# A change to a kernel

A Trainium2 kernel in raw Bass. Each change is traced through the code before it is run; then its result is given, and at the end why.

## The inputs

From the reference program:

~~~python
D_MODEL = 1024
BATCH = 1
SEQ = 256
DEPTH = 2
HEAD_DIM = 64
N_HEADS = D_MODEL // HEAD_DIM
D_FF = 4 * D_MODEL
DECAY_LORA = 64
AAA_LORA = 64
GATE_LORA = 160
N_SHIFT_MIX = 6
BLOCK_Q = 128
N_A_LAYERS = DEPTH // 2
N_B_LAYERS = DEPTH - N_A_LAYERS
NORM_EPS = 1e-6
GN_EPS = 64e-5
N_MIXERS = 2
NEG = -1e30
D_FF_2 = 4 * D_MODEL
RET_HEADS = 4
RET_DK = D_MODEL // RET_HEADS
RET_DV = 2 * RET_DK
RET_CHUNK = 128
RET_THETA = 10000.0
RET_IN = 2 * RET_HEADS * RET_DK + 2 * RET_HEADS * RET_DV
MOBA_HEADS = 8
MOBA_DH = D_MODEL // MOBA_HEADS
MOBA_BLOCK = 256
MOBA_TOPK = 3
MOBA_QCHUNK = 8
ROPE_THETA = 500000.0
ROPE_DIM = MOBA_DH // 4
MOBA_IN = 3 * MOBA_HEADS * MOBA_DH
_drawn_inputs = setup_inputs
def setup_inputs(seed=0):
    out = dict(first_inputs(seed))
    for name, value in second_inputs(seed + 1).items():
        if name != "x":
            out[name + "_2"] = value
    return out
def setup_inputs(seed=0):
    import zlib
    import numpy as np
    out = dict(_drawn_inputs(seed))
    spreads = {}
    factors = {'rwkv_w1': 8.0,
     'rwkv_w2': 8.0,
     'rwkv_a0': 2.977,
     'rwkv_a1': 3.052,
     'rwkv_a2': 3.171,
     'rwkv_k_k': 4.025,
     'rwkv_lnx_w': 2.787,
     'rwkv_lnx_b': 5.155,
     'kv_norm_g': 2.99,
     'k_norm_g': 5.84,
     'attn_norm_g': 5.918,
     'q_norm_g': 6.089,
     'ln_mlp_post_1_2': 2.787,
     'ln_mix_post_1_2': 2.904}
    for name, (base, spread) in spreads.items():
        noise = np.random.default_rng([zlib.crc32(name.encode()), seed]).standard_normal(out[name].shape)
        drawn = base * np.exp(spread * noise) if base else spread * noise
        out[name] = __import__('jax').numpy.asarray(drawn.astype(out[name].dtype))
    for name, factor in factors.items():
        out[name] = (out[name] * factor).astype(out[name].dtype)
    return out
~~~

## The kernel

This version passes the check below. Parts that the changes do not touch are left out, as marked.

~~~python
from contextlib import ExitStack
import numpy as np
import concourse.bass as bass
from concourse import mybir
F32 = mybir.dt.float32
F32R = mybir.dt.float32r
ACT = mybir.ActivationFunctionType
ALU = mybir.AluOpType
AXX = mybir.AxisListType.X
P = 128
D = 1024
T = 256
FF = 4096
MT = T // P
KT = D // P
RAW_RING, SPLIT_RING = 4, 2
# ... lines 17 to 22 stand in the diff
ROPE = 32
NORM_EPS, GN_EPS = 1e-6, 64e-5
NEG = -1e30
GEMMS = [("k", 8, 2), ("v", 8, 2), ("r", 8, 2), ("rwo", 8, 2), ("mlp0", 0, 0),
# ... lines 27 to 29 left out
READER = {"r": "act", "k": "act", "v": "act", "rwo": "sum", "fk": "act", "fv": "act", "fq": "act",
# ... lines 31 to 50 left out
U0, CHUNK0, READ_COUNT, UNITS = plan()
# ... lines 52 to 55 left out
TURNS = [("rwkv", "rwkv_norm_g", 8, True, 0), ("rwo", None, 8, False, 0), ("mlp0", "mlp_norm_g0", 8, True, 0),
# ... lines 57 to 74 left out
FEEDS = ("rwo", "mlp0", "kv", "attn", "mlp1", "ret", "mlp2", "moba", "mlp3")
def turn_bank(name, b):
    return (6, 7, 4, 5)[b] if name in FEEDS else 4 + b % 4
def constants():
    f = np.float32
    i = np.arange(P)
    c = {"ident": np.eye(P, dtype=f)}
# ... lines 82 to 94 stand in the diff
    c["head_spread"] = (i[:, None] == (32 * (h // 2 % 4) + 2 * (h // 8) + h % 2)[None, :]).astype(f)
    c["head_blocks"] = (i[:, None] // HD == i[None, :] // HD).astype(f)
    c["ones_row"] = np.ones((1, KT * T), f)
    causal = np.where(i[:, None] >= i[None, :], 0.0, NEG).astype(f)
    c["causal"] = np.concatenate([causal, np.zeros((P, P), f), causal], 1)
    h = np.arange(RET_H, dtype=f)
    lg = np.log(1.0 - 2.0 ** (-5.0 - h.astype(np.float64)))
    t = np.arange(T)
# ... lines 103 to 117 left out
CONST_KEEP = ["ident", "pair_masks", "scan_masks", "head_window", "head_blocks", "causal"]
def build(nc, a, out):
    with ExitStack() as ctx:
        def sb(name, shape, dt=F32):
            return ctx.enter_context(nc.sbuf_tensor(name, shape, dt))
        def sem(name):
            return ctx.enter_context(nc.semaphore(name))
# ... lines 125 to 131 left out
        keep = {n: sb(f"c_{n}", list(a[n].shape)) for n in CONST_KEEP if n != "causal"}
        ident = keep["ident"]
# ... lines 134 to 139 left out
        psum = [ctx.enter_context(nc.psum_tensor(f"bank{i}", [P, 512], F32)) for i in range(8)]
        def at(off, *dims):
            n = int(np.prod(dims))
            assert off + n <= NA, (off, dims)
            v = arena[:, off:off + n]
            names = "abcd"[:len(dims)]
            if len(dims) == 1:
                return v
            return v.rearrange(f"p ({' '.join(names)}) -> p {' '.join(names)}", **dict(zip(names, dims)))
# ... lines 149 to 160 left out
        bonus = small[:, 32:64]
# ... lines 162 to 177 left out
        E1, E2 = at(8240, KT * 2, LW), at(0, KT * 2, LW)
        kkT, sqT, rn = at(10496, KT, T), at(12544, KT, T), at(22784, T)
# ... lines 180 to 186 stand in the diff
        KB = at(9264, 4, P)
        KKSQ = at(14592, KT, T)
# ... lines 189 to 191 left out
        BONUS = raw[:, 2].rearrange("p k (a t) -> p (k a) t", a=2)
# ... lines 193 to 218 left out
        raw_landed = [sem(f"raw_landed{i}") for i in range(RAW_RING)]
        hi_done, lo_done, unit_used = sem("hi_done"), sem("lo_done"), sem("unit_used")
        acc_read = {"act": sem("acc_read_act"), "dve": sem("acc_read_dve")}
        spread_in = sem("spread_in")
        x_in = [sem(f"x_in{i}") for i in range(4)]
        ident_in, const_in, vecs_in, lora_in = sem("ident_in"), sem("const_in"), sem("vecs_in"), sem("lora_in")
        lnrow_in, fox_in, ret_in, moba_in = sem("lnrow_in"), sem("fox_in"), sem("ret_in"), sem("moba_in")
        post_in, out_done = sem("post_in"), sem("out_done")
        ss_done, ms_done, sd_done, rstd_done, xn_ready = (sem(n) for n in (
            "ss_done", "ms_done", "sd_done", "rstd_done", "xn_ready"))
        xn_act = sem("xn_act")
        turned, turned_hi, turned_lo, hT_ready = sem("turned"), sem("turned_hi"), sem("turned_lo"), sem("hT_ready")
        residual, eps_ready = sem("residual"), sem("eps_ready")
        row_ready, half_done = sem("row_ready"), sem("half_done")
        pss_done, pms_done, psd_done, ptmp_done = (sem(n) for n in (
            "pss_done", "pms_done", "psd_done", "ptmp_done"))
        up_done, up_low, up_sum, square_done, h_hi, h_lo = (sem(n) for n in (
            "up_done", "up_low", "up_sum", "square_done", "h_hi", "h_lo"))
        dve_step, pool_step = sem("dve_step"), sem("pool_step")
        first_mixed, first_hi, first_lo, mixed, mix_hi, mix_lo, lora1, lora1_act, lora2, lora2_read = (sem(n) for n in (
            "first_mixed", "first_hi", "first_lo", "mixed", "mix_hi", "mix_lo", "lora1", "lora1_act", "lora2", "lora2_read"))
        lw_ready, centred, exps_ready, sq_ready, sums_ready, sums_ms, sums_sd, rn_ready, rn_spread, spread_read = (
            sem(n) for n in ("lw_ready", "centred", "exps_ready", "sq_ready", "sums_ready", "sums_ms", "sums_sd",
                             "rn_ready", "rn_spread", "spread_read"))
        bonus_prod, bonus_sum, bonus_read, prepared, rho_ready, scale_ready = (sem(n) for n in (
            "bonus_prod", "bonus_sum", "bonus_read", "prepared", "rho_ready", "scale_ready"))
# ... lines 245 to 253 stand in the diff
                "keys_turned", "keys_ready", "state_prod", "state_ready"))
        kappa_ready, cleared = sem("kappa_ready"), sem("cleared")
        y_centred, y_squared, gn_ms, gn_sd, y_done, gate_ready = (sem(n) for n in (
            "y_centred", "y_squared", "gn_ms", "gn_sd", "y_done", "gate_ready"))
        wf_hi, wf_lo, f_prod, f_z, f_abs, f_ln, negc_ready, zeroed, bias_in = (sem(n) for n in (
            "wf_hi", "wf_lo", "f_prod", "f_z", "f_abs", "f_ln", "negc_ready", "zeroed", "bias_in"))
        logits, masked, maxed, expd, e_turned, pt_ready, av_prod, att_out = (sem(n) for n in (
            "logits", "masked", "maxed", "expd", "e_turned", "pt_ready", "av_prod", "att_out"))
        rope_swapped, rope_cos, roped = sem("rope_swapped"), sem("rope_cos"), sem("roped")
        rotated, scores, decayed, ret_prod, ret_ss, ret_ms, ret_sd, ret_out = (sem(n) for n in (
            "rotated", "scores", "decayed", "ret_prod", "ret_ss", "ret_ms", "ret_sd", "ret_out"))
        block = ctx.enter_context(nc.Block())
# ... lines 266 to 268 left out
        def _(sp):
# ... lines 270 to 278 left out
            sp.dma_start(ident[:, :], a["ident"]).then_inc(ident_in, 16)
# ... lines 280 to 285 left out
            for n in CONST_KEEP[1:-1]:
                sp.dma_start(keep[n][:, :], a[n]).then_inc(const_in, 16)
# ... lines 288 to 307 left out
        def _(act):
            done = [0]
            def hi_unit(u):
# ... lines 311 to 313 left out
                act.activation(whi[:, u % SPLIT_RING], raw[:, u % RAW_RING], ACT.Copy).then_inc(hi_done, 1)
# ... lines 315 to 331 left out
            def norm_first():
# ... lines 333 to 336 left out
                for f in range(2):
                    s = slice(f * UN, (f + 1) * UN)
                    act.activation(XN[:, 1, s], X[:, 1, s], ACT.Copy, scale=norm_rstd[:, 1:2]).then_inc(xn_act, 1)
            def fetch(func):
                act.activation(small[:, 0:1], eps_col, func)
            def turn_hi(name, banks=None):
                i = TI[name]
                _, g, kt, _, half = TURNS[i]
# ... lines 345 to 371 left out
            def by_token(dst, func=ACT.Copy):
                return lambda n, j, b: act.activation(dst[:, j, n * UN:(n + 1) * UN], b[:, :], func,
                                                      scale=norm_rstd[:, j:j + 1])
# ... lines 375 to 433 left out
            def attention(a0, heads, L, E, PT, name):
                for h in range(heads + 1):
                    if h < heads:
# ... lines 437 to 439 left out
                        for m in range(MT):
                            c0, c1 = (0, P) if m == 0 else (P, 3 * P)
# ... lines 442 to 447 left out
                    if h >= 1:
# ... lines 449 to 452 left out
                        act.activation(PT[:, g % 2], psum[2 + g % 2][:, 0:384], ACT.Copy).then_inc(pt_ready, 1)
# ... lines 454 to 463 left out
            for b in range(4):
# ... lines 465 to 467 left out
                act.activation(XH[:, 2 * b:2 * b + 2], XM[0][:, 2 * b:2 * b + 2], ACT.Copy).then_inc(first_hi, 1)
            def mix_to_hi(order, half):
                act.wait_ge(mixed, order)
                act.activation(XH[:, half * KT:(half + 1) * KT], XM[order % 2], ACT.Copy).then_inc(mix_hi, 1)
# ... lines 472 to 479 left out
            act.activation(ta[0:LORA, :], psum[5][0:LORA, 0:T], ACT.Copy).then_inc(lora1_act, 1)
# ... lines 481 to 485 left out
            for q, (dst, bias) in enumerate(((sT, "w0"), (aT, "a0"))):
# ... lines 487 to 492 left out
                if q == 0:
                    act.wait_ge(lora2_read, 4)
                    act.wait_ge(mix_lo, 2)
                    act.activation(lwT, sT, ACT.Copy, scale=-float(np.exp(-0.5))).then_inc(lw_ready, 1)
# ... lines 497 to 499 left out
            act.activation(E2, Lx, ACT.Exp, scale=-1.0).then_inc(exps_ready, 1)
# ... lines 501 to 504 left out
            for b in range(4):
                act.wait_ge(lora2, 8 + b + 1)
                act.activation(G[:, b // 2, (b % 2) * UN:(b % 2 + 1) * UN], psum[4 + b][:, :], ACT.Copy)\
# ... lines 508 to 512 left out
            def corner(c):
                for f in range(2):
# ... lines 515 to 520 stand in the diff
            def group_norm(r):
                act.wait_ge(y_centred, r + 1)
                act.activation(YQ, Y[:, r // 2, (r % 2) * UN:(r % 2 + 1) * UN], ACT.Square).then_inc(y_squared, 1)
                act.wait_ge(gn_ms, r + 1)
                act.activation(gn_var, gn_var, ACT.Sqrt).then_inc(gn_sd, 1)
# ... lines 526 to 545 stand in the diff
                    act.activation(SR[g % 2], psum[4][:, 0:256], ACT.Copy, scale=-1.0).then_inc(rhs_ready, 1)
                    if c == 0:
                        act.wait_ge(keys_turned, g + 1)
                        act.activation(KB, psum[6][:, :].rearrange("p (h s) -> p h s", h=4), ACT.Copy)\
                            .then_inc(keys_ready, 1)
                    act.wait_ge(sa_prod, G_ + 1)
                    act.activation(SA[g % 2], psum[4][:, 256:512], ACT.Copy).then_inc(sa_ready, 1)
                    if c and g == 3:
# ... lines 554 to 559 stand in the diff
            hi_upto(U0["rwo"] + 4 + 1)
            turn_hi("mlp0", (0, 1))
            hi_upto(U0["rwo"] + 4 + 2)
# ... lines 563 to 587 left out
            act.activation(WFH, wf.rearrange("p k n -> p (k n)"), ACT.Copy).then_inc(wf_hi, 1)
# ... lines 589 to 593 left out
            act.activation(fl[0:NH, :], fl[0:NH, :], ACT.Exp, scale=-1.0).then_inc(f_abs, 1)
            act.wait_ge(f_abs, 2)
            act.activation(fl[0:NH, :], fl[0:NH, :], ACT.Ln, bias=1.0).then_inc(f_ln, 1)
# ... lines 597 to 663 left out
        def _(dve):
            done = [0]
            steps = [0]
            def step(ins):
                steps[0] += 1
                ins.then_inc(dve_step, 1)
                dve.wait_ge(dve_step, steps[0])
# ... lines 671 to 674 left out
            def lo_upto(n):
                while done[0] < min(n, UNITS):
                    lo_unit(done[0])
                    done[0] += 1
# ... lines 679 to 704 left out
            def turn_lo(name, banks=None):
                i = TI[name]
                _, g, kt, _, half = TURNS[i]
# ... lines 708 to 815 left out
            def attention(a0, heads, scale, L, CAUSAL, dh, O, name):
                per = 512 // (MT * dh)
                for h in range(heads + 4):
                    if h < heads:
# ... lines 820 to 822 left out
                        dve.scalar_tensor_tensor(L[:, h % 2], psum[h % 2][:, 0:384], scale, CAUSAL,
                                                 ALU.mult, ALU.add).then_inc(masked, 1)
                        dve.wait_ge(masked, a0 + h + 1)
                        for m in range(MT):
                            c0, c1 = (0, P) if m == 0 else (P, 3 * P)
# ... lines 828 to 848 left out
            def mix_to_lo(j, order, half):
                dve.wait_ge(mix_hi, j)
                s = slice(half * KT, (half + 1) * KT)
                dve.tensor_tensor(XL[:, s], XM[order % 2], XH[:, s].bitcast(F32), ALU.subtract).then_inc(mix_lo, 1)
            def first_to_lo(b):
                dve.wait_ge(first_hi, b + 1)
                s = slice(2 * b, 2 * b + 2)
                dve.tensor_tensor(XL[:, s], XM[0][:, s], XH[:, s].bitcast(F32), ALU.subtract).then_inc(first_lo, 1)
# ... lines 857 to 895 left out
            dve.tensor_tensor(Lx, Lx, mids.broadcast_to((P, 2 * KT, LW)), ALU.subtract).then_inc(centred, 1)
# ... lines 897 to 908 left out
            dve.scalar_tensor_tensor(kT, sqT, 1.0, kT, ALU.add, ALU.mult).then_inc(prepared, 1)
# ... lines 910 to 920 left out
            b16 = BE.rearrange("p k (c t) -> p (k c) t", c=2)
            step(dve.tensor_tensor(aT, kkT, aT, ALU.mult))
            dve.tensor_tensor(b16, b16, E2[:, :, 1:LW], ALU.mult).then_inc(prepared, 1)
# ... lines 924 to 955 stand in the diff
                    dve.wait_ge(y_prod, G_ - 1)
                if c == 0 and g < 2:
                    dve.wait_ge(cleared, g + 1)
                for h in range(4):
                    dve.wait_ge(pair_prod, 4 * G_ + h + 1)
                    b = psum[h][:, 0:3 * P].rearrange("p (b t) -> p b t", b=3)
                    for rows, ts in ((slice(0, HD), slice(0, HD)), (slice(0, P), slice(HD, P))):
                        ins = dve.tensor_tensor(M2[g % 2][rows, h, :, ts], b[rows, :, ts], pm[rows, :, ts], ALU.mult)
                    ins.then_inc(pair_masked, 1)
            def state(g):
                dve.wait_ge(state_prod, g + 1)
                for pp in range(2):
                    p = 2 * g + pp
                    dve.scalar_tensor_tensor(S0[:, p], psum[7][:, pp * P:(pp + 1) * P], state_scale[:, p:p + 1],
                                             keep["head_blocks"][:, :], ALU.mult, ALU.mult).then_inc(state_ready, 1)
            def group_norm(r, part):
                y2 = Y[:, r // 2, (r % 2) * UN:(r % 2 + 1) * UN]
                y = y2.rearrange("p (h d) -> p h d", h=8)
                if part == 0:
                    dve.wait_ge(y_ready, 2 * r + 2)
                    step(dve.tensor_reduce(gn_mean, y, AXX, ALU.add))
                    step(dve.tensor_scalar(gn_mean, gn_mean, 1.0 / HD, None, ALU.mult))
                elif part == 1:
                    dve.tensor_tensor(y, y, gn_mean.unsqueeze(2).broadcast_to((P, 8, HD)), ALU.subtract)\
                        .then_inc(y_centred, 1)
                elif part == 2:
                    dve.wait_ge(y_squared, r + 1)
                    step(dve.tensor_reduce(gn_var, YQ.rearrange("p (h d) -> p h d", h=8), AXX, ALU.add))
                    dve.tensor_scalar(gn_var, gn_var, 1.0 / HD, GN_EPS, ALU.mult, ALU.add).then_inc(gn_ms, 1)
                elif part == 3:
                    dve.wait_ge(gn_sd, r + 1)
                    step(dve.reciprocal(gn_var, gn_var))
                    step(dve.tensor_tensor(y, y, gn_var.unsqueeze(2).broadcast_to((P, 8, HD)), ALU.mult))
                elif part == 4:
                    dve.wait_ge(gate_ready, r + 1)
                    step(dve.tensor_tensor(y2, y2, G[:, r // 2, (r % 2) * UN:(r % 2 + 1) * UN], ALU.mult))
                else:
                    dve.tensor_tensor(y2, y2, V[:, r // 2, (r % 2) * UN:(r % 2 + 1) * UN], ALU.add)\
                        .then_inc(y_done, 1)
            def first_work(i):
                if i < 2:
                    dve.wait_ge(acc_read["act"], READ_COUNT[CHUNK0["r"] + i][1])
                    q = slice(i * KT, (i + 1) * KT)
                    dve.tensor_tensor(AR[:, q, 1], r16[:, q], E1[:, q, 1:LW], ALU.mult).then_inc(rho_ready, 1)
                elif i == 2:
                    dve.wait_ge(rho_ready, 2)
                    dve.wait_ge(kappa_ready, 1)
                    dve.wait_ge(lo_done, U0["rwo"])
                    for p in range(KT):
                        ins = dve.scalar_tensor_tensor(BONUS[:, p].rearrange("p (c t) -> p c t", c=2),
# ... lines 1006 to 1030 stand in the diff
                group_norm(3, part)
            turn_lo("rwo", (0, 1))
            for part in range(3, 6):
                group_norm(3, part)
            turn_lo("rwo", (2, 3))
            residual_chunks("rwo", "mlp0")
# ... lines 1037 to 1047 left out
            dve.tensor_tensor(WFL, wf.rearrange("p k n -> p (k n)"), WFH.bitcast(F32), ALU.subtract).then_inc(wf_lo, 1)
# ... lines 1049 to 1065 left out
            dve.tensor_scalar(fz[0:NH, :], fz[0:NH, :], fbias[0:NH, :], None, ALU.add).then_inc(f_z, 1)
# ... lines 1067 to 1082 left out
            dve.tensor_scalar(negc[0:NH, :], fc[0:NH, :], -8.0, None, ALU.mult).then_inc(negc_ready, 1)
# ... lines 1084 to 1097 left out
            for i, (name, dst) in enumerate((("rq", rQ), ("rk", rK))):
                for n in range(2):
# ... lines 1100 to 1103 left out
                    for j in range(2):
# ... lines 1105 to 1111 left out
                        dve.tensor_tensor(dst[:, h, 1], rB[s][:, 0], rA[s][:, 1], ALU.add).then_inc(rotated, 1)
# ... lines 1113 to 1123 left out
            def head_norm(h):
                dve.wait_ge(ret_ss, 2 * h + 2)
                s = ret_sums[:, 2 * h:2 * h + 2]
                dve.tensor_scalar(s, s, 1.0 / RET_DV, NORM_EPS, ALU.mult, ALU.add).then_inc(ret_ms, 1)
# ... lines 1128 to 1169 left out
            def rope(i, name, src, b):
# ... lines 1171 to 1178 left out
                dve.tensor_tensor(x, mTMP[0:ROPE], mTMP2[0:ROPE], ALU.add).then_inc(roped, 1)
# ... lines 1180 to 1197 left out
        @block.gpsimd
        def _(pool):
            pool.wait_ge(const_in, 16 * (len(CONST_KEEP) - 2))
            pool.wait_ge(lora2, 12)
            pool.dma_start(SPREAD.rearrange("p k f -> p (k f)"), a["head_spread"]).then_inc(spread_in, 16)
            pool.wait_ge(prepared, 2)
# ... lines 1204 to 1216 stand in the diff
                v, gt = V[:, c, cols], G[:, c, cols]
                v3 = v.rearrange("p (h d) -> p h d", h=8)
                bs = bonus[:, c * NH + (r % 2) * 8:c * NH + (r % 2) * 8 + 8]
# ... lines 1220 to 1222 left out
                pool.tensor_tensor(v3, v3, bs.unsqueeze(2).broadcast_to((P, 8, HD)), ALU.mult).then_inc(pool_step, 1)
                pool.wait_ge(pool_step, n + 1)
                pool.tensor_tensor(v, v, LNROW[:, 1, cols], ALU.add).then_inc(pool_step, 1)
# ... lines 1226 to 1228 left out
                pool.tensor_tensor(gt, gt, LNROW[:, 0, cols], ALU.mult).then_inc(gate_ready, 1)
            first_turn(0)
            pool.wait_ge(rho_ready, 2)
            pool.memset(M2[0][HD:P, :, :, 0:HD].rearrange("p h b t -> p (h b) t"), 0.0).then_inc(cleared, 1)
# ... lines 1233 to 1239 stand in the diff
            for r in range(4):
# ... lines 1241 to 1243 left out
            pool.dma_start(fbias[0:NH, :], a["f_bias"]).then_inc(fox_in, 16)
# ... lines 1245 to 1268 left out
        def _(pe):
# ... lines 1270 to 1356 left out
            def mlp(i, after):
                b, name, t0 = U0[f"mlp{i}"], f"mlp{i}", 4 * MLP_STEPS * i
                def up(u, j, kg):
                    pe.wait_ge(lo_done, u + 1)
                    for f in range(UK):
                        t = 4 * j + f
                        bank = psum[up_bank(t)]
# ... lines 1364 to 1415 left out
            def head_spread(i, r):
                pe.wait_ge(rn_ready, i + 1)
                pe.wait_ge(spread_in, 16 if i == 0 else 32)
                for p in range(KT):
                    q, j = p // 4, p % 4
                    rows = slice(32 * j, 32 * j + 32)
# ... lines 1422 to 1425 left out
            def attention(a0, heads, dh, q_of, k_of, E, PT, V_, name, O):
                per = 512 // (MT * dh)
                def head_logits(h):
                    if h >= 2:
                        pe.wait_ge(masked, a0 + h - 1)
                    for m in range(MT):
                        c0, n = (0, P) if m == 0 else (P, T)
# ... lines 1433 to 1518 left out
            def half_tiles(c, f, blk):
                rows, ts = slice(f * HD, (f + 1) * HD), slice(c * P + blk * HD, c * P + (blk + 1) * HD)
                return rows, ts, slice(blk * HD, (blk + 1) * HD)
            def prepare(c):
# ... lines 1523 to 1526 left out
                else:
                    pe.wait_ge(sa_ready, 4)
                    pe.wait_ge(y_ready, 4)
                    pe.wait_ge(keys_ready, 4)
                    pe.wait_ge(state_ready, 8)
# ... lines 1532 to 1545 stand in the diff
                        ins = pe.matmul(psum[f][0:HD, p * HD:(p + 1) * HD], BE[rows, p, ts], AR[rows, 2 * p + c, 0, HD:P],
                                        start=(p == 0), stop=(p == KT - 1))
# ... lines 1548 to 1560 stand in the diff
                    pe.wait_ge(pair_masked, 4 * G_)
                for pp in range(2):
                    p = 2 * g + pp
                    for s, src in enumerate((kT, BE)):
                        for f in range(2):
                            rows = slice(f * HD, (f + 1) * HD)
# ... lines 1567 to 1570 left out
                            else:
                                pe.matmul(b[:, 2 * P:3 * P], w, AR[rows, 2 * p + c, 1], start=False, stop=True)\
                                    .then_inc(pair_prod, 1)
            def carried(c, g, bank, which):
                for pp in range(2):
                    p = 2 * g + pp
                    pe.matmul(psum[bank][:, pp * P:(pp + 1) * P], AR[:, 2 * p + c, which], S0[:, p],
                              start=(pp == 0), stop=False)
# ... lines 1579 to 1587 stand in the diff
                            pe.wait_ge(corner_ready, 2 * c + f + 1)
                            if c == 0 and f == 0:
# ... lines 1590 to 1630 stand in the diff
                    pe.wait_ge(pair_masked, 4 * G_ + 4)
                    if G_:
# ... lines 1633 to 1671 left out
                        ins = pe.matmul(psum[5][:, h * HD:(h + 1) * HD], M2[g % 2][:, h, 2],
                                        SA[g % 2][:, h * HD:(h + 1) * HD], start=False, stop=(h == 3))
# ... lines 1674 to 1679 stand in the diff
                            o = psum[7][:, pp * P:(pp + 1) * P]
                            pe.matmul(o, KB[:, pp], SA[g % 2][:, pp * P:(pp + 1) * P], start=(pp == 0), stop=False)
# ... lines 1682 to 1685 left out
            turn("rwo", Y, (0, 1))
# ... lines 1687 to 1705 left out
            for k in range(KT):
                cols = slice(k * NH, (k + 1) * NH)
                pe.matmul(psum[5][0:NH, :], WFH[:, cols], XHL[:, k].rearrange("p h t -> p (h t)"), start=(k == 0), stop=False)
                pe.matmul(psum[5][0:NH, 0:T], WFL[:, cols], XH[:, k], start=False, stop=(k == KT - 1))
            spread_row(norm_rstd, 6, 0, NH).then_inc(f_prod, 1)
# ... lines 1711 to 1803 left out
def laid_out(i):
# ... lines 1805 to 1814 left out
    rows = {"lnx_w": f["rwkv_lnx_w"][0], "lnx_b": f["rwkv_lnx_b"][0]}
# ... lines 1816 to 1822 left out
    cols = np.arange(D).reshape(RET_H, P, 2).transpose(0, 2, 1).reshape(-1)
# ... lines 1824 to 1846 left out
~~~

## The check

Each version is built for the chip and then run in the instruction-level simulator with its race detector on. The run must end, and the outputs must be finite and agree with the reference within bounds. A version can fail by a data race, a semaphore race, a deadlock, NaN or inf, wrong values, a read of memory that it has not written, or a refusal by the build. The simulator fills memory that was never written with NaN and refuses most reads of bytes that still belong to an earlier tile. The race detector takes semaphore waits and drains, with what follows from them, as order. Queue order serves between TensorE's matmuls and transposes, except in the row-tile case below; on another engine it does not order a compute instruction's write after an earlier compute instruction's read, whatever the distance. It also counts as data races, when nothing orders them, two engines on one PSUM bank and 32-partition quadrant, reads included; two matmuls from different row tiles of one tiling mode into one bank and quadrant; and two Pool instructions in which different Q7 cores both read or both write the same 16 partitions, the cores being counted from each operand's start partition. A wait on an engine's compute instruction covers its earlier compute instructions. Most reads of SBUF or PSUM bytes last written under another tensor's name are refused, padding included.

## Change 1, to the kernel above

~~~diff
--- before.py
+++ after.py
@@ -17,6 +17,7 @@
 UK, UN = 4, 512
 NH = 16
 HD = 64
+SB = 32
 LORA, GATE = 64, 160
 RET_H, RET_DV = 4, 512
 MOBA_H, MOBA_D = 8, 128
@@ -82,13 +83,14 @@
     strict = (i[:, None] < i[None, :]).astype(f)
     incl = (i[:, None] <= i[None, :]).astype(f)
     c["pair_masks"] = np.concatenate([strict, incl, incl], 1)
-    j = np.arange(HD)
+    j = np.arange(SB)
     lm = []
-    for m in (1, 2, 4, 8, 16, 32):
+    for m in (1, 2, 4, 8, 16):
         b = j // m
         lm.append(((b[:, None] % 2 == 1) & (b[None, :] == b[:, None] - 1)).astype(f))
-    half = [strict[0:HD, 0:HD], -lm[0].T, -lm[0], np.eye(HD, dtype=f)] + lm[1:]
-    c["scan_masks"] = np.tile(np.concatenate(half, 1), (2, 1))
+    block = [strict[0:SB, 0:SB], -lm[0].T, -lm[0], np.eye(SB, dtype=f)] + lm[1:]
+    place = (np.arange(HD)[None, :] == (i % HD)[:, None]).astype(f)
+    c["scan_masks"] = np.concatenate([np.tile(np.concatenate(block, 1), (4, 1)), place], 1)
     c["head_window"] = np.zeros((P, 142), f)
     c["head_window"][i, 14 + i // HD] = 1.0
     h = np.arange(D) // HD
@@ -180,7 +182,13 @@
         AR = at(4128, KT * 2, 2, P)
         BE = aT
         Y = at(0, MT, D)
-        MB, X2, TI_, TT_ = (at(10496 + 1024 * i, 2, KT, HD) for i in range(4))
+        TI_, X2, T32, TT_ = (at(10496 + 1024 * i, 2, KT, HD) for i in range(4))
+        T32 = T32.rearrange("p f k s -> p f (k s)").rearrange("p f (w k s) -> p f w k s", w=2, s=SB)
+        TI32, TT32 = T32[:, :, 0], T32[:, :, 1]
+        A32 = TI_.rearrange("p f k s -> p f (k s)").rearrange("p f (w k s) -> p f w k s", w=2, s=SB)
+        MB, CA = A32[:, :, 0], A32[:, :, 1]
+        H32 = TT_.rearrange("p f k s -> p f (k s)").rearrange("p f (w k s) -> p f w k s", w=2, s=SB)
+        PM32, HN = H32[:, :, 0], H32[:, :, 1]
         PM = [at(1024, 2, KT, HD), at(8240, 2, KT, HD)]
         M2 = [at(14592, 4, 3, P), raw[:, 2].rearrange("p k n -> p (k n)")[:, UN:4 * UN].rearrange(
             "p (h b t) -> p h b t", h=4, b=3)]
@@ -245,9 +253,12 @@
         pair_prod, pair_masked, half_prod, half_masked, inv_prod, inv_doubled, step_prod, doubled = (sem(n) for n in (
             "pair_prod", "pair_masked", "half_prod", "half_masked", "inv_prod", "inv_doubled", "step_prod", "doubled"))
         beta_prod, beta_ready, turn_prod, ti_ready, tt_half, tt_ready, corner_prod, corner_ready, p1_prod, p1_ready, \
-            t12_prod, t12_ready, t22_ready = (sem(n) for n in (
+            t12_prod, t12_ready, t22_ready, ca_ready, hn_prod, hn_ready, ti64_prod, ti64_ready, tt64_prod, \
+            tt64_ready, bonus_copied, bonus_turned = (sem(n) for n in (
                 "beta_prod", "beta_ready", "turn_prod", "ti_ready", "tt_half", "tt_ready", "corner_prod",
-                "corner_ready", "p1_prod", "p1_ready", "t12_prod", "t12_ready", "t22_ready"))
+                "corner_ready", "p1_prod", "p1_ready", "t12_prod", "t12_ready", "t22_ready", "ca_ready",
+                "hn_prod", "hn_ready", "ti64_prod", "ti64_ready", "tt64_prod", "tt64_ready", "bonus_copied",
+                "bonus_turned"))
         rhs_prod, rhs_ready, sa_prod, sa_ready, y_prod, y_ready, keys_turned, keys_ready, state_prod, \
             state_ready = (sem(n) for n in (
                 "rhs_prod", "rhs_ready", "sa_prod", "sa_ready", "y_prod", "y_ready",
@@ -515,6 +526,10 @@
                     act.wait_ge(corner_prod, 2 * c + f + 1)
                     act.activation(X2[0:HD, f], psum[f][0:HD, :].rearrange("p (h s) -> p h s", h=KT), ACT.Copy)\
                         .then_inc(corner_ready, 1)
+                for f in range(2):
+                    act.wait_ge(beta_prod, 2 * c + f + 1)
+                    act.activation(CA[:, f], psum[4 + f][:, 256:512].rearrange("p (h s) -> p h s", h=KT), ACT.Copy)\
+                        .then_inc(ca_ready, 1)
             corner(0)
             read_chunk("r", 1, by_feature(rT))
             hi_upto(U0["rwo"] + 2)
@@ -526,20 +541,33 @@
             for c in range(2):
                 if c == 0:
                     act.wait_ge(bonus_sum, 1)
-                    act.activation(bonus, psum[7][:, 0:32], ACT.Copy).then_inc(bonus_read, 1)
+                    act.activation(rn, psum[7][:, 0:T], ACT.Copy).then_inc(bonus_copied, 1)
                 else:
                     corner(1)
-                    group_norm(0)
                     group_norm(1)
+                for f in range(2):
+                    act.wait_ge(hn_prod, 2 * c + f + 1)
+                    act.activation(HN[:, f], psum[f][:, 0:256].rearrange("p (h s) -> p h s", h=KT), ACT.Copy, scale=-1.0)\
+                        .then_inc(hn_ready, 1)
+                for f in range(2):
+                    act.wait_ge(ti64_prod, 2 * c + f + 1)
+                    act.activation(TI_[0:HD, f], psum[2 + f][0:HD, :].rearrange("p (h s) -> p h s", h=KT), ACT.Copy)\
+                        .then_inc(ti64_ready, 1)
                 for f in range(2):
                     act.wait_ge(p1_prod, 2 * c + f + 1)
                     act.activation(X2[HD:P, f], psum[f][HD:P, :].rearrange("p (h s) -> p h s", h=KT), ACT.Copy)\
                         .then_inc(p1_ready, 1)
                 for f in range(2):
                     act.wait_ge(t12_prod, 2 * c + f + 1)
-                    act.activation(PM[c][HD:P, f], TT_[HD:P, f], ACT.Copy).then_inc(t22_ready, 1)
                     act.activation(PM[c][0:HD, f], psum[2 + f][0:HD, :].rearrange("p (h s) -> p h s", h=KT),
                                    ACT.Copy, scale=-1.0).then_inc(t12_ready, 1)
+                if c == 0:
+                    act.wait_ge(bonus_turned, 1)
+                    for q in range(2):
+                        act.activation(
+                            bonus[:, q * NH:(q + 1) * NH].rearrange("p (b j f) -> p j b f", b=2, j=4),
+                            psum[7][:, T + q * P:T + (q + 1) * P].rearrange("p (j w) -> p j w", j=4)[:, :, 0:4]
+                            .rearrange("p j (b f) -> p j b f", b=2), ACT.Copy).then_inc(bonus_read, 1)
                 for g in range(4):
                     G_ = 4 * c + g
                     act.wait_ge(rhs_prod, G_ + 1)
@@ -554,6 +582,8 @@
                         group_norm(2)
                     act.wait_ge(y_prod, G_ + 1)
                     act.activation(Y[:, c, g * 256:(g + 1) * 256], psum[5][:, 0:256], ACT.Copy).then_inc(y_ready, 1)
+                if c == 0:
+                    group_norm(0)
             turn_hi("rwo", (0, 1))
             group_norm(3)
             turn_hi("rwo", (2, 3))
@@ -924,32 +954,38 @@
             dve.tensor_tensor(AR[:, :, 0], kk16, E1[:, :, 0:P], ALU.mult).then_inc(prepared, 1)
             dve.wait_ge(scale_ready, 1)
             dve.wait_ge(const_in, 16 * (len(CONST_KEEP) - 2))
-            masks = keep["scan_masks"][:, :].rearrange("p (i s) -> p i s", s=HD)
+            masks = keep["scan_masks"][:, 0:8 * SB].rearrange("p (i s) -> p i s", s=SB)
             pm = keep["pair_masks"][:, :].rearrange("p (b t) -> p b t", b=3)
             def eight(i):
-                return masks[:, i:i + 1].broadcast_to((P, KT, HD))
+                return masks[:, i:i + 1].broadcast_to((P, KT, SB))
             def bank8(b):
-                return psum[b][:, :].rearrange("p (h s) -> p h s", h=KT)
+                return psum[b][:, 0:KT * SB].rearrange("p (h s) -> p h s", h=KT)
             def prepare(c):
                 for f in range(2):
                     dve.wait_ge(beta_prod, 2 * c + f + 1)
                     dve.tensor_tensor(MB[:, f], bank8(4 + f), eight(0), ALU.mult).then_inc(beta_ready, 1)
                 for f in range(2):
                     dve.wait_ge(turn_prod, 2 * c + f + 1)
-                    step(dve.tensor_tensor(TI_[:, f], bank8(6 + f), eight(2), ALU.mult))
-                    dve.tensor_tensor(TI_[:, f], TI_[:, f], eight(3), ALU.add).then_inc(ti_ready, 1)
+                    step(dve.tensor_tensor(TI32[:, f], bank8(6 + f), eight(2), ALU.mult))
+                    dve.tensor_tensor(TI32[:, f], TI32[:, f], eight(3), ALU.add).then_inc(ti_ready, 1)
             def level(c, i, work):
                 for f in range(2):
-                    n = 10 * c + 2 * i + f
+                    n = 8 * c + 2 * i + f
                     dve.wait_ge(half_prod, n + 1)
-                    dve.tensor_tensor(PM[c][:, f], bank8(f), eight(4 + i), ALU.mult).then_inc(half_masked, 1)
+                    dve.tensor_tensor(PM32[:, f], bank8(f), eight(4 + i), ALU.mult).then_inc(half_masked, 1)
+                for f in range(2):
+                    n = 8 * c + 2 * i + f
+                    dve.wait_ge(inv_prod, n + 1)
+                    dve.tensor_tensor(TI32[:, f], TI32[:, f], bank8(2 + f), ALU.subtract).then_inc(inv_doubled, 1)
+                    dve.wait_ge(step_prod, n + 1)
+                    dve.tensor_tensor(TT32[:, f], TT32[:, f], bank8(4 + f), ALU.subtract).then_inc(doubled, 1)
                 work(i)
+            def last_level(c):
                 for f in range(2):
-                    n = 10 * c + 2 * i + f
-                    dve.wait_ge(inv_prod, n + 1)
-                    dve.tensor_tensor(TI_[:, f], TI_[:, f], bank8(2 + f), ALU.subtract).then_inc(inv_doubled, 1)
-                    dve.wait_ge(step_prod, n + 1)
-                    dve.tensor_tensor(TT_[:, f], TT_[:, f], bank8(4 + f), ALU.subtract).then_inc(doubled, 1)
+                    b = psum[4 + f][:, :].rearrange("p (h s) -> p h s", h=KT)
+                    dve.wait_ge(tt64_prod, 2 * c + f + 1)
+                    dve.tensor_copy(TT_[:, f], b).then_inc(tt64_ready, 1)
+                    dve.tensor_copy(PM[c][HD:P, f], b[HD:P]).then_inc(t22_ready, 1)
             def pair_mask(c, g):
                 G_ = 4 * c + g
                 if G_ >= 2:
@@ -1006,25 +1042,29 @@
                                                        AR[:, 2 * p:2 * p + 2, 1], gain("r_k", p),
                                                        k16[:, 2 * p:2 * p + 2], ALU.mult, ALU.mult)
                     ins.then_inc(bonus_prod, 1)
-                elif i == 3:
-                    lo_upto(U0["rwo"] + 2)
             def norm_work(i):
-                for r, part in ([(0, 0), (0, 1)], [(0, 2), (0, 3), (0, 4)], [(0, 5), (1, 0), (1, 1)],
-                                [(1, 2), (1, 3)], [(1, 4), (1, 5)])[i]:
+                for r, part in ([(0, 3), (0, 4)], [(0, 5), (1, 0), (1, 1)], [(1, 2), (1, 3)], [(1, 4), (1, 5)])[i]:
                     group_norm(r, part)
             prepare(0)
             dve.wait_ge(kappa_ready, 1)
             for c in range(2):
                 if c:
                     prepare(1)
-                for i in range(5):
+                for i in range(4):
                     level(c, i, norm_work if c else first_work)
+                last_level(c)
                 for g in range(4):
                     pair_mask(c, g)
                     if c == 0 and g:
                         state(g - 1)
+                        if g < 3:
+                            lo_upto(U0["rwo"] + g)
+                        else:
+                            group_norm(0, 0)
+                            group_norm(0, 1)
                 if c == 0:
                     state(3)
+                    group_norm(0, 2)
             for part in range(6):
                 group_norm(2, part)
             for part in range(3):
@@ -1204,13 +1244,13 @@
             pool.wait_ge(exps_ready, 2)
             pool.tensor_tensor(k16, k16, E2[:, :, 1:LW], ALU.mult).then_inc(kappa_ready, 1)
             def first_turn(c):
-                masks = keep["scan_masks"][:, :].rearrange("p (i s) -> p i s", s=HD)
+                masks = keep["scan_masks"][:, 0:8 * SB].rearrange("p (i s) -> p i s", s=SB)
                 for f in range(2):
                     pool.wait_ge(beta_ready, 2 * c + f + 1)
-                    pool.tensor_tensor(TT_[:, f], MB[:, f], masks[:, 1:2].broadcast_to((P, KT, HD)), ALU.mult)\
+                    pool.tensor_tensor(TT32[:, f], MB[:, f], masks[:, 1:2].broadcast_to((P, KT, SB)), ALU.mult)\
                         .then_inc(tt_half, 1)
                     pool.wait_ge(tt_half, 2 * c + f + 1)
-                    pool.tensor_tensor(TT_[:, f], TT_[:, f], masks[:, 3:4].broadcast_to((P, KT, HD)), ALU.add)\
+                    pool.tensor_tensor(TT32[:, f], TT32[:, f], masks[:, 3:4].broadcast_to((P, KT, SB)), ALU.add)\
                         .then_inc(tt_ready, 1)
             def gate(r):
                 c, cols, n = r // 2, slice((r % 2) * UN, (r % 2 + 1) * UN), 3 * r
@@ -1233,7 +1273,7 @@
             pool.wait_ge(lo_done, U0["rwo"])
             for i in range(2):
                 pool.dma_start(LNROW[:, i], a[ROWS[i]].partition_broadcast(P)).then_inc(lnrow_in, 16)
-            pool.wait_ge(bonus_read, 1)
+            pool.wait_ge(bonus_read, 2)
             pool.memset(M2[1][HD:P, :, :, 0:HD].rearrange("p h b t -> p (h b) t"), 0.0).then_inc(cleared, 1)
             first_turn(1)
             pool.wait_ge(lnrow_in, 32)
@@ -1532,14 +1572,21 @@
                     pe.wait_ge(pair_masked, 16)
                 for turned_ in range(2):
                     for p in range(KT):
-                        for f, blk in ((0, 0), (1, 1), (0, 1), (1, 0)):
-                            rows, ts, cols = half_tiles(c, f, blk)
-                            o = psum[4 + 2 * turned_ + f][cols, p * HD:(p + 1) * HD]
-                            be, kap = BE[rows, p, ts], AR[rows, 2 * p + c, 0, cols]
-                            ins = pe.matmul(o, kap if turned_ else be, be if turned_ else kap, start=(p == 0),
-                                            stop=(p == KT - 1))
-                            if p == KT - 1 and (f, blk) in ((0, 1), (1, 0)):
-                                ins.then_inc(turn_prod if turned_ else beta_prod, 1)
+                        for b in range(4):
+                            for f in range(2):
+                                rows, cols = slice(f * HD, (f + 1) * HD), slice(b * SB, (b + 1) * SB)
+                                ts = slice(c * P + b * SB, c * P + (b + 1) * SB)
+                                o = psum[4 + 2 * turned_ + f][cols, :].rearrange("p (w k s) -> p k w s", w=2, s=SB)[:, p]
+                                be, kap = BE[rows, p, ts], AR[rows, 2 * p + c, 0, cols]
+                                if turned_:
+                                    ins = pe.matmul(o[:, 0], kap, be, start=(p == 0), stop=(p == KT - 1))
+                                elif b % 2:
+                                    ins = pe.matmul(o[:, 0], be, kap, start=(p == 0), stop=(p == KT - 1))
+                                else:
+                                    kap = AR[rows, 2 * p + c, 0, b * SB:(b + 2) * SB].rearrange("p (w s) -> p w s", w=2)
+                                    ins = pe.matmul(o, be, kap, start=(p == 0), stop=(p == KT - 1))
+                                if p == KT - 1 and b == 3:
+                                    ins.then_inc(turn_prod if turned_ else beta_prod, 1)
                 for p in range(KT):
                     for f in range(2):
                         rows, ts, _ = half_tiles(c, f, 0)
@@ -1548,13 +1595,67 @@
                         if p == KT - 1:
                             ins.then_inc(corner_prod, 1)
             chunk("r", 1, "feature", 0, mid=(4, lambda: prepare(0)))
-            def both(bank, w, x, f):
+            def four(bank, w, x, f):
                 for p in range(KT):
-                    for blk in range(2):
-                        rows = slice(blk * HD, (blk + 1) * HD)
-                        ins = pe.matmul(psum[bank][rows, p * HD:(p + 1) * HD], w[rows, f, p], x[rows, f, p],
+                    for b in range(4):
+                        rows = slice(b * SB, (b + 1) * SB)
+                        ins = pe.matmul(psum[bank][rows, p * SB:(p + 1) * SB], w[rows, f, p], x[rows, f, p],
                                         start=(p == 0), stop=(p == KT - 1))
                 return ins
+            place = keep["scan_masks"][:, 8 * SB:8 * SB + HD]
+            def last_level(c):
+                for f in range(2):
+                    pe.wait_ge(inv_doubled, 8 * c + 6 + f + 1)
+                    pe.wait_ge(ca_ready, 2 * c + f + 1)
+                    for p in range(KT):
+                        for b in (0, 2):
+                            rows, out_ = slice(b * SB, (b + 1) * SB), slice((b + 1) * SB, (b + 2) * SB)
+                            ins = pe.matmul(psum[f][out_, p * SB:(p + 1) * SB], CA[rows, f, p], TI32[rows, f, p],
+                                            start=(p == 0), stop=(p == KT - 1))
+                    ins.then_inc(hn_prod, 1)
+                for f in range(2):
+                    pe.wait_ge(doubled, 8 * c + 6 + f + 1)
+                    for p in range(KT):
+                        for b in range(4):
+                            rows, cols = slice(b * SB, (b + 1) * SB), slice(p * HD, (p + 1) * HD)
+                            pe.matmul(psum[4 + f][rows, cols], TI32[rows, f, p], place[rows, :], start=(p == 0),
+                                      stop=(p == KT - 1 and b % 2 == 1))
+                        for b in range(2):
+                            rows, cols = slice(b * SB, (b + 1) * SB), slice(p * HD, (p + 1) * HD)
+                            pe.matmul(psum[2 + f][rows, cols], TT32[rows, f, p], place[rows, :], start=(p == 0),
+                                      stop=(p == KT - 1 and b == 0))
+                for f in range(2):
+                    pe.wait_ge(hn_ready, 2 * c + f + 1)
+                    for p in range(KT):
+                        c0 = p * HD
+                        ins = pe.matmul(psum[2 + f][SB:HD, c0:c0 + SB], TT32[SB:HD, f, p], HN[SB:HD, f, p], start=False,
+                                        stop=(p == KT - 1))
+                    ins.then_inc(ti64_prod, 1)
+                    for p in range(KT):
+                        c0 = p * HD + SB
+                        for b in (1, 3):
+                            rows, out_ = slice(b * SB, (b + 1) * SB), slice((b - 1) * SB, b * SB)
+                            ins = pe.matmul(psum[4 + f][out_, c0:c0 + SB], HN[rows, f, p], TT32[rows, f, p], start=False,
+                                            stop=(p == KT - 1))
+                    ins.then_inc(tt64_prod, 1)
+                for f in range(2):
+                    pe.wait_ge(ti64_ready, 2 * c + f + 1)
+                    for p in range(KT):
+                        ins = pe.matmul(psum[f][HD:P, p * HD:(p + 1) * HD], X2[0:HD, f, p], TI_[0:HD, f, p],
+                                        start=(p == 0), stop=(p == KT - 1))
+                    ins.then_inc(p1_prod, 1)
+                if c == 0:
+                    pe.wait_ge(bonus_copied, 1)
+                    for q in range(2):
+                        ins = pe.transpose(psum[7][:, T + q * P:T + (q + 1) * P], rn[:, q * P:(q + 1) * P], ident[:, :])
+                    ins.then_inc(bonus_turned, 1)
+                for f in range(2):
+                    pe.wait_ge(tt64_ready, 2 * c + f + 1)
+                    pe.wait_ge(p1_ready, 2 * c + f + 1)
+                    for p in range(KT):
+                        ins = pe.matmul(psum[2 + f][0:HD, p * HD:(p + 1) * HD], X2[HD:P, f, p], TT_[HD:P, f, p],
+                                        start=(p == 0), stop=(p == KT - 1))
+                    ins.then_inc(t12_prod, 1)
             def pair_products(c, g):
                 G_ = 4 * c + g
                 if g:
@@ -1579,9 +1680,9 @@
             for c in range(2):
                 if c:
                     prepare(1)
-                for i in range(5):
+                for i in range(4):
                     for f in range(2):
-                        n = 10 * c + 2 * i + f
+                        n = 8 * c + 2 * i + f
                         if i == 0:
                             pe.wait_ge(ti_ready, 2 * c + f + 1)
                             pe.wait_ge(tt_ready, 2 * c + f + 1)
@@ -1590,41 +1691,27 @@
                                 pe.wait_ge(acc_read["act"], READ_COUNT[CHUNK0["r"] + 1][1])
                         else:
                             pe.wait_ge(inv_doubled, n - 1)
-                        both(f, MB, TI_, f).then_inc(half_prod, 1)
-                    if c == 0 and i == 4:
-                        pe.wait_ge(bonus_prod, 1)
-                        for q in range(2 * KT):
-                            cq, p = q // KT, q % KT
-                            ins = pe.matmul(psum[7][:, 16 * cq + 2 * p:16 * cq + 2 * p + 2],
-                                            BONUS[:, p, cq * P:(cq + 1) * P], keep["head_window"][:, 14:16],
-                                            start=(q == 0), stop=(q == 2 * KT - 1))
-                        ins.then_inc(bonus_sum, 1)
+                        four(f, MB, TI32, f).then_inc(half_prod, 1)
                     for f in range(2):
-                        n = 10 * c + 2 * i + f
+                        n = 8 * c + 2 * i + f
                         pe.wait_ge(half_masked, n + 1)
                         if i:
                             pe.wait_ge(doubled, n - 1)
-                        both(2 + f, TT_, PM[c], f).then_inc(inv_prod, 1)
-                        both(4 + f, PM[c], TT_, f).then_inc(step_prod, 1)
-                for f in range(2):
-                    pe.wait_ge(inv_doubled, 10 * c + 8 + f + 1)
+                        four(2 + f, TT32, PM32, f).then_inc(inv_prod, 1)
+                        four(4 + f, PM32, TT32, f).then_inc(step_prod, 1)
+                if c == 0:
+                    pe.wait_ge(bonus_prod, 1)
                     for p in range(KT):
-                        ins = pe.matmul(psum[f][HD:P, p * HD:(p + 1) * HD], X2[0:HD, f, p], TI_[0:HD, f, p],
-                                        start=(p == 0), stop=(p == KT - 1))
-                    ins.then_inc(p1_prod, 1)
-                for f in range(2):
-                    pe.wait_ge(doubled, 10 * c + 8 + f + 1)
-                    pe.wait_ge(p1_ready, 2 * c + f + 1)
-                    for p in range(KT):
-                        ins = pe.matmul(psum[2 + f][0:HD, p * HD:(p + 1) * HD], X2[HD:P, f, p], TT_[HD:P, f, p],
-                                        start=(p == 0), stop=(p == KT - 1))
-                    ins.then_inc(t12_prod, 1)
+                        q, j = p // 4, p % 4
+                        ins = pe.matmul(psum[7][SB * j:SB * j + SB, 0:T], keep["head_window"][:, 14 - 2 * q:46 - 2 * q],
+                                        BONUS[:, p], start=(q == 0), stop=(q == 1))
+                    ins.then_inc(bonus_sum, 1)
+                last_level(c)
                 pe.wait_ge(t12_ready, 2 * c + 2)
                 pe.wait_ge(t22_ready, 2 * c + 2)
                 if c == 0:
                     pe.wait_ge(kappa_ready, 1)
                     pe.wait_ge(rho_ready, 2)
-                    pe.wait_ge(bonus_read, 1)
                 pair_products(c, 0)
                 for g in range(4):
                     G_ = 4 * c + g
@@ -1674,6 +1761,7 @@
                     ins.then_inc(y_prod, 1)
                     if c == 0:
                         pe.wait_ge(keys_ready, g + 1)
+                        pe.wait_ge(bonus_read, 2)
                         if g:
                             pe.wait_ge(state_ready, 2 * g)
                         for pp in range(2):
~~~

### Trace

1. The hunks, in the diff's order.
- `SB = 32`; `scan_masks` becomes eight 32-wide masks plus a 64-wide `place` (320 columns, was 9 × 64 = 576).
- Arena views: `TI_`, `X2`, `T32`, `TT_` at 10496 + 1024·i. `TI32`/`TT32` are halves of T32, `MB`/`CA` halves of TI_, `PM32`/`HN` halves of TT_.
- Semaphores: `ca_ready`, `hn_*`, `ti64_*`, `tt64_*`, `bonus_copied`, `bonus_turned`.
- ACT: `corner` also copies `CA` from banks 4 and 5; HN, TI_ and bonus copies; `group_norm(0)` moves.
- DVE: 32-wide `prepare`, four levels, `last_level` copying banks 4 and 5; group-norm parts and lo splits move.
- Pool: `first_turn` on TT32; `bonus_read` 2.
- PE: `prepare` in 32-column quadrants, `four`, `last_level`, bonus sum in bank 7 as rows, then transposes; `bonus_read` wait moved.

2. Masks and views. The block list has strict, -lm0ᵀ, -lm0, eye and lm[1:] (four), so eight entries. `eight(4 + i)` with i = 0..3 reaches 7, the last. `place` is columns 256 to 320. Each view holds 2·8·64 = 1024 words, so w·k·s = 2·8·32 = 512 per f fits.

3. Overlap of MB/CA with TI_. Can the write `TI_[0:HD, f]` destroy MB or CA early? It waits `ti64_prod`, issued after the HN matmuls, which wait `hn_ready`, after `hn_prod`, whose matmuls read CA. MB's readers in the TensorE chain, the half matmuls, are earlier and their completion is covered through `half_masked`; Pool's read of MB in `first_turn` comes before `tt_ready`, which PE awaits. The order holds. TT_ over PM32/HN: the copy waits `tt64_prod`, whose matmuls are the last readers of HN for that f.

4. PE `prepare`. For b = 0, p = 0, the matmul has K = 64 at rows f·64 and M = 32, and writes quadrant 0 of bank 4+f at columns 0:32 and 256:288. For b = 1 it writes only `o[:, 0]`, columns 0:32 of quadrant 1. Each f has its own bank, so row tiles do not mix in a bank. `start=(p == 0)` occurs once per quadrant. `beta_prod` sits on p = 7, b = 3, for each f.

5. Unwritten PSUM in CA? `psum[4 + f][:, 256:512]` is copied on all 128 partitions, while odd quadrants of w=1 are not written by this stage. For c = 0 the gate copies `psum[4 + b][:, :]` were read from the same banks earlier, so those words were written under the same name. `last_level` takes CA only at b = 0 and 2, so the stale rows never enter a product.

6. Who reads banks 4 and 5 at that moment? DVE in `prepare`:
`dve.wait_ge(beta_prod, 2 * c + f + 1)` then `dve.tensor_tensor(MB[:, f], bank8(4 + f), eight(0), ALU.mult).then_inc(beta_ready, 1)`.
ACT in `corner`:
`act.wait_ge(beta_prod, 2 * c + f + 1)` then `act.activation(CA[:, f], psum[4 + f][:, 256:512]...)`.
For c = 0, f = 0 both are released by beta_prod ≥ 1 and both read bank 4, all four quadrants: DVE columns 0:256, ACT columns 256:512. Disjoint columns do not help: the Trainium skill's PSUM page states that ScalarE and VectorE reads of one bank and quadrant collide, reads against reads included, even at different columns.

7. Does another line order the two reads? ACT first waits `corner_prod` 1 and 2. The PE corner matmuls follow the turned matmuls in the PE stream with no wait between, so `corner_prod` does not depend on `beta_ready`. `beta_ready` is waited on by Pool in `first_turn`; no printed ACT line before CA waits on it, on `ti_ready` or on `tt_ready`. In the reverse direction, DVE's MB waits `scale_ready`, `const_in` and `beta_prod`, and `ca_ready` is awaited only by PE in `last_level`, much later. The two reads are therefore unordered. For c = 1, f = 1 the threshold is 4 on both sides and nothing new intervenes. Four pairs are exposed.

8. PE `last_level`, banks 4 and 5. The `place` matmul at b = 0 has rows 0:32 and output quadrant 0 of bank 4+f. Later the HN matmul at b = 1 has rows 32:64 and `out_` 0:32, so row tile 1 accumulates into quadrant 0 of the same bank. Does a wait separate them? The only one is `hn_ready`. It follows from `hn_prod`, which was raised before the place matmuls were issued. For f = 1 `doubled` 8c + 8 is likewise older. Both are 32×32 tiles, and the PSUM page says different row tiles may not access one bank and quadrant together. Queue order does not serve across row tiles, so this is a second unordered pair; b = 3 into quadrant 2 is the same.

9. Bank 2+f in the same phase: place at b = 1 and the TT32/HN matmul both use rows 32:64 and quadrant 1, one row tile, so queue order serves. Bank f: the HN product puts rows 0 into quadrant 1, after half products from rows 32; DVE's read and `half_masked`, waited on by PE, separate those.

10. Bonus path. Bank 7 is written in rows 32j with K = 128, window columns 14-2q to 46-2q (12..46, inside 142). ACT copies columns 0:256 to `rn`, PE waits `bonus_copied` and transposes into columns 256:512, ACT waits `bonus_turned`, and the state matmul in bank 7 waits `bonus_read` 2. This closes.

11. Level counters: n = 8c + 2i + f, so the last is 7 for c = 0 and PE waits 8c + 6 + f + 1 = 7 and 8. They match. DVE lo work: g = 1, 2 call `lo_upto(U0["rwo"] + g)`, reaching + 2 as before. No wait cycle appears: `group_norm(0)` on ACT comes after its c = 0 y reads, and DVE's parts 0 and 1 come at g = 3.

12. Weighing. Step 6 is met first, at c = 0, and holds on every schedule because no wait links ACT's CA read and DVE's MB read of bank 4+f; the row-tile pair in step 8 follows later. Values otherwise look consistent and no deadlock appears. The forecast is a data race through a PSUM bank conflict, found at the first `prepare`/`corner`.

Verdict before the run: it fails with a data race (chance of passing: 4 in 100).

### Result

The version failed with a data race.

~~~text
PsumBankConflict: PSUM bank conflict (core 0): Activation READ(bank4) and the earlier DVE READ(bank4) both use PSUM bank 4, partitions 0-31, and nothing orders them: the earlier instruction is DVE instruction #130 and engine Activation is only synchronized with DVE instructions through #129.
Prior Instruction I-2706 : DVE TensorTensor wait:S[beta_prod]>=1 out=[dt.float32@arena_set+10496:[[24320, 128], [1, 256]]] in=[dt.float32@bank4_set:[[512, 128], [1, 256]], dt.float32@c_scan_masks_set:[[320, 128], [0, 8], [1, 32]]] op=AluOpType.mult  update:S[beta_ready]++1
Current Instruction I-639 : ACT Activation wait:S[beta_prod]>=1 out=[dt.float32@arena_set+10752:[[24320, 128], [1, 256]]] in=[dt.float32@bank4_set+256:[[512, 128], [1, 256]], 0, 1, 0] func=ActivationFunctionType.Copy  update:S[ca_ready]++1
~~~

## Trying a fix

Step 6 found it: the ACT read into `CA` and DVE #130 into `MB` share bank 4 on `beta_prod` >= 1, with ACT synchronized through #129. ACT must await `beta_ready`, PE `ca_ready` before overwriting banks 4 and 5; step 8's row tiles need a completion wait.

~~~diff
--- before.py
+++ after.py
@@ -264,5 +264,5 @@
                 "rhs_prod", "rhs_ready", "sa_prod", "sa_ready", "y_prod", "y_ready",
                 "keys_turned", "keys_ready", "state_prod", "state_ready"))
-        kappa_ready, cleared = sem("kappa_ready"), sem("cleared")
+        kappa_ready, cleared, place_done = sem("kappa_ready"), sem("cleared"), sem("place_done")
         y_centred, y_squared, gn_ms, gn_sd, y_done, gate_ready = (sem(n) for n in (
             "y_centred", "y_squared", "gn_ms", "gn_sd", "y_done", "gate_ready"))
@@ -528,5 +528,5 @@
                         .then_inc(corner_ready, 1)
                 for f in range(2):
-                    act.wait_ge(beta_prod, 2 * c + f + 1)
+                    act.wait_ge(beta_ready, 2 * c + f + 1)
                     act.activation(CA[:, f], psum[4 + f][:, 256:512].rearrange("p (h s) -> p h s", h=KT), ACT.Copy)\
                         .then_inc(ca_ready, 1)
@@ -1623,6 +1623,7 @@
                         for b in range(2):
                             rows, cols = slice(b * SB, (b + 1) * SB), slice(p * HD, (p + 1) * HD)
-                            pe.matmul(psum[2 + f][rows, cols], TT32[rows, f, p], place[rows, :], start=(p == 0),
-                                      stop=(p == KT - 1 and b == 0))
+                            ins = pe.matmul(psum[2 + f][rows, cols], TT32[rows, f, p], place[rows, :], start=(p == 0),
+                                            stop=(p == KT - 1 and b == 0))
+                    ins.then_inc(place_done, 1)
                 for f in range(2):
                     pe.wait_ge(hn_ready, 2 * c + f + 1)
@@ -1632,4 +1633,5 @@
                                         stop=(p == KT - 1))
                     ins.then_inc(ti64_prod, 1)
+                    pe.wait_ge(place_done, 2 * c + f + 1)
                     for p in range(KT):
                         c0 = p * HD + SB
@@ -1687,4 +1689,5 @@
                             pe.wait_ge(ti_ready, 2 * c + f + 1)
                             pe.wait_ge(tt_ready, 2 * c + f + 1)
+                            pe.wait_ge(ca_ready, 2 * c + f + 1)
                             pe.wait_ge(corner_ready, 2 * c + f + 1)
                             if c == 0 and f == 0:
~~~

`beta_ready` follows DVE's read of the same bank, and `ca_ready` now precedes the first step product there, which for c = 1 no other wait covers. `place_done` reaches 2c + f + 1 once per half, before the crossed HN products. ACT now depends on DVE's `prepare`; likely no left-out wait closes a cycle. The main remaining risk is an arena overlap, such as `rn` or the moved group norm, hidden so far. Chance of passing: 70 in 100.

The patched version passed the check.

The run confirms that the patched version passes; no hunk ran alone, and it was not run on a chip. The patch cures the fault. Its `ca_ready` wait stands before the level-0 half products in bank f, earlier than needed; beside `half_masked` would do, and the wait in `last_level` is now redundant. The forecast's deadlock remark rested on left-out lines.

## Why change 1 failed

The deciding rule is the check's: two engines on one bank and quadrant conflict, reads included. The Trainium skill's PSUM page says the same, at disjoint columns too. Before the change no conflict of this kind arose in `prepare` and `corner`: DVE read banks 4 to 7, while ACT's `corner` read banks 0 and 1.

The same rule covers level 0's `four(4 + f, PM32, TT32, f)`, which writes bank 4+f after the `CA` read and had no order against it at c = 1.

The row-tile pair has its own rule: queue order does not serve two matmuls from different row tiles of one tiling mode into one bank and quadrant. The old `both` products kept each 64-row tile in its own half.

On a chip the fault would strike whenever the two reads overlap in time, as a shared release invites: the page measured ScalarE-with-VectorE reads raising `PSUM_COLLISION`, mostly with wrong data. This kernel was not run on a chip.

The trace in hindsight. Steps 6 and 7 decided it: same threshold, same bank and quadrants, and no ACT wait on `beta_ready`.

Step 8's second fault, `place` against the HN product from another row tile in bank 4+f, is real by the check's row-tile rule but was not reached in the failing run. The patched version does not have it: `place_done` is raised after the place matmuls and awaited before the crossed HN products.

One gap: step 7 noted that `ca_ready` is awaited only in `last_level`, but did not follow PE's level-0 writes of bank 4+f, which at c = 1 nothing ordered after the `CA` read. At c = 0 PE's `acc_read["act"]` wait before level 0 covers it, since ACT reads that `r` chunk after `corner(0)`. The patched version's added wait closes that too.

To carry over. When a change gives a second engine a copy out of a PSUM bank and 32-partition quadrant that another engine already reads, check that one read is ordered after the other's completion, directly or through a chain of waits, even for disjoint columns; waiting on the producer alone does not do it. Then check that the next matmul into that bank and quadrant is ordered after both reads.
